# A change to a kernel

A Trainium2 kernel in raw Bass. Each change is traced through the code before it is run; then its result is given, and at the end why.

## The inputs

From the reference program:

~~~python
D_MODEL = 1024
BATCH = 1
SEQ = 256
DEPTH = 2
N_A_LAYERS = DEPTH // 2
N_B_LAYERS = DEPTH - N_A_LAYERS
N_SUBLAYERS = 3
GLA_HEADS = 4
GLA_DK = D_MODEL // 2 // GLA_HEADS
GLA_DV = D_MODEL // GLA_HEADS
GLA_GATE_RANK = 16
GLA_TAU = 16.0
GLA_CHUNK = 64
MLA_HEADS = 8
QK_NOPE = 128
QK_ROPE = 64
V_HEAD = 128
KV_LORA = 256
Q_LORA = 384
ROPE_THETA = 10000.0
Q_BLOCK = 128
D_FF = 2816
EPS = 1e-6
MAX_POS_OFFSET = 1024
N_MIXERS = 2
N_CONV_LAYERS = (DEPTH + N_MIXERS - 1) // N_MIXERS
N_ATTN_LAYERS = DEPTH // N_MIXERS
CONV_WIDTH = 3
ATT_HEADS = 8
ATT_HEAD_DIM = D_MODEL // (2 * ATT_HEADS)
PEER_HEADS = 8
PEER_KEYS = 128
PEER_N_EXPERTS = PEER_KEYS * PEER_KEYS
PEER_TOPK = 16
PEER_QK_DIM = 256
PEER_HALF = PEER_QK_DIM // 2
PEER_CHUNK = 128
DEEPNORM_ALPHA = (2.0 * DEPTH) ** 0.25
DEEPNORM_BETA = (8.0 * DEPTH) ** -0.25
LN_EPS = 1e-5
_drawn_inputs = setup_inputs
def setup_inputs(seed=0):
    out = dict(first_inputs(seed))
    for name, value in second_inputs(seed + 1).items():
        if name != "x":
            out[name + "_2"] = value
    return out
def setup_inputs(seed=0):
    import zlib
    import numpy as np
    out = dict(_drawn_inputs(seed))
    spreads = {}
    factors = {'kv_cond_b': 6.726, 'mla_g_q': 3.668, 'attn_subln_g_2': 22.784}
    for name, (base, spread) in spreads.items():
        noise = np.random.default_rng([zlib.crc32(name.encode()), seed]).standard_normal(out[name].shape)
        drawn = base * np.exp(spread * noise) if base else spread * noise
        out[name] = __import__('jax').numpy.asarray(drawn.astype(out[name].dtype))
    for name, factor in factors.items():
        out[name] = (out[name] * factor).astype(out[name].dtype)
    return out
~~~

## The kernel

This version passes the check below. Parts that the changes do not touch are left out, as marked.

~~~python
from contextlib import ExitStack
import numpy as np
import concourse.bass as bass
from concourse import mybir
F32 = mybir.dt.float32
I32 = mybir.dt.int32
U32 = mybir.dt.uint32
ALU = mybir.AluOpType
ACT = mybir.ActivationFunctionType
AX = mybir.AxisListType.X
P = 128
T = 256
TB = T // P
D = 1024
KD = D // P
HALF = 512
FF = 2816
FT = FF // P
EPS = 1e-6
LN_EPS = 1e-5
GH, GDK, GDV, GRANK, GTAU, CH = 4, 128, 256, 16, 16.0, 64
NCH = T // CH
MH, NOPE, ROPE, VH, KVL, QL = 8, 128, 64, 128, 256, 384
THETA = 10000.0
AH, ADH = 8, 64
PH, PK, NK = 8, 16, 128
NSLOT = PH * PK
ALPHA = 4.0 ** 0.25
LAMBDA_INIT = 0.8 - 0.6 * float(np.exp(-0.3))
NEG = -3.0e38
MISC = 10
RING = 4
ARENA = 14608
HALVES = 3
PAIRS = 8
GROUP = 2
STEPS = NSLOT // GROUP
CHUNKS = 24
KEYS_UNIT, LAST_QUERY, SCORE_UNIT = 2, (11, 12, 17, 18, 20, 21, 26, 27), ((5, 8, 16, 25), (13, 19, 22, 28))
CHOSEN = (1, 2, 4, 6, 3, 5, 7, 8)
CONV_HOME, CONV_B_UNITS = (0, 1, 2, 3, 0, 1, 2, 3, 0, 1, 2, 1, 2, 1), 12
FIRST_GROUPS = 4
FIRST_CHUNKS, FIRST_UNITS, BLOCK_UNITS = 8, 29, 35
CHUNK_UNIT = (2, 3, 4, 5, 6, 7, 8, 9, 10, 11, 13, 14, None, None, None, None, 23, 24, 25, 27, 28, 30, 31, 33)
TURN_UNIT = (12, 15, 16, 17)
BLOCK_KEYS_UNIT, BLOCK_SCORE_UNIT = 22, (26, 29, 32, 34)
STAGES = [("ffn", 0), ("gla", 0), ("ffn", 1), ("kv", 0), ("ffn", 2), ("mla", 0), ("ffn", 3),
          ("conv", 0)]
UNITS = {"ffn": 4 + FT, "gla": 4 + 1 + 2 + 2 + 4 + 4 + 2 + 2 + 2 + 2 + 6 + 4 + 4,
         "kv": 4 + 2 + 2 + 4 + 4, "mla": 4 + 2 + 2 + 4 + 2 + 2 + 3 * 8,
         "conv": 4 + 1 + 12}
LOADS = {"ffn": 11 + 6, "gla": 7 + 2, "kv": 3, "mla": 3 + 2, "conv": 6 + 1 + 2 + 5}
MOD_ROWS = {"kv": 2}
def pieces_of(n, lo, hi):
    return [(n, j) for j in range(lo, hi)]
BESIDE = {0: pieces_of(0, 4, 6) + pieces_of(1, 0, 6) + pieces_of(2, 0, 4) + pieces_of(3, 0, 4),
          2: pieces_of(2, 4, 6) + pieces_of(4, 0, 4) + pieces_of(5, 4, 6) + pieces_of(5, 0, 4) + pieces_of(8, 2, 4),
          4: pieces_of(4, 4, 6) + pieces_of(6, 0, 4) + pieces_of(7, 0, 4) + pieces_of(9, 0, 4),
          6: pieces_of(6, 4, 6) + pieces_of(7, 4, 6) + pieces_of(8, 4, 6) + pieces_of(9, 4, 6) + pieces_of(8, 0, 2)
          + pieces_of(10, 0, 6)}
PIECES = [piece for n in (0, 2, 4, 6) for piece in BESIDE[n]]
ROWS = ((0, 2), (1, 2), (2, 2), (5, 2), (4, 2), (6, 2), (7, 2), (8, 2), (9, 2), (8, 0), (8, 1), (10, 0), (10, 1), (10, 2))
class Turn:
    def __init__(self):
        self.n = 0
    def next(self, k=1):
        self.n += k
        return self.n
class Stage:
    def __init__(self, n, kind, which, unit, load, mod):
        self.n, self.kind, self.which = n, kind, which
        self.u, self.w, self.m = unit, load, mod
        self.mods = 2 * MOD_ROWS.get(kind, 3)
def plan(upto):
    stages, u, w, m = [], 0, 0, 0
    for n, (kind, which) in enumerate(STAGES[:upto]):
        stages.append(Stage(n, kind, which, u, w, m))
        u += UNITS[kind]
        w += LOADS[kind]
        m += stages[-1].mods
    return stages
def build(nc, a, out, upto=len(STAGES)):
    stages = plan(upto)
    with ExitStack() as ctx:
        _program(nc, ctx, a, out, stages)
def _program(nc, ctx, a, out, stages):
    def sb(name, shape, dt=F32):
        return ctx.enter_context(nc.sbuf_tensor(name, shape, dt))
    def sem(name):
        return ctx.enter_context(nc.semaphore(name))
    ring = sb("ring", [P, RING, 4096])
    mring = sb("mring", [P, 2, 4, HALF])
    macc = sb("macc", [P, 2, HALF])
    brow = sb("brow", [P, 2, HALF])
    M = sb("M", [P, 2, 3, D])
    x = sb("x", [P, TB, D])
    h = sb("h", [P, TB, D])
    hT = sb("hT", [P, KD, T])
    arena = sb("arena", [P, ARENA])
    ident = sb("ident", [P, P])
# ... lines 101 to 107 stand in the diff
    gout = sb("gout", [P, 256])
    lamt = sb("lamt", [P, 4 * ADH])
    sums, roots = small[:, 40:42], small[:, 42:44]
    stats = small[:, 128:160]
    lam2, neg_lam = small[:, 2:4], small[:, 4:5]
    eps6, eps5 = small[:, 0:1], small[:, 1:2]
    lnst = small[:, 16:40].rearrange("p (b s n) -> p b s n", b=2, s=2)
    lnag = small[:, 44:48].rearrange("p (b n) -> p b n", b=2)
    def view(off, *dims):
        n = int(np.prod(dims))
        assert off + n <= ARENA
        v = arena[:, off:off + n]
        if len(dims) == 2:
            return v.rearrange("p (a b) -> p a b", a=dims[0])
        if len(dims) == 3:
            return v.rearrange("p (a b c) -> p a b c", a=dims[0], b=dims[1])
        return v
    cb = view(6144, KD, P)
    actT = view(0, FT, T)
    sg = view(FT * T, 2, T)
    knT = view(6144, MH, T)
    vmla = view(8192, TB, D)
    krT = view(10240, 2, T)
    g_q, g_k = view(0, GH, T), view(1024, GH, T)
    g_la = view(2048, TB, 512)
    g_eu = view(2048, GH, T)
    g_b = view(3072, GH, T)
    g_tmp = view(3072, TB, 512)
    g_ktok = view(3072, TB, 512)
    g_junk = view(3072, 8, GDV)
    g_eb, g_en = view(4096, GH, T), view(5120, GH, T)
    g_v, g_r = view(6144, TB, D), view(8192, TB, D)
    g_att = view(10240, TB, GH, P)
    g_st = view(0, NCH - 1, GH, GDV)
    g_low = view(11264, T)
    g_wup = view(11520, 512)
    brs = arena[0:1, 12032:12544]
    m_c, m_cT = view(0, TB, QL), view(768, 3, T)
    m_qr, m_qrT = view(1536, TB, 512), view(2560, 4, T)
    m_qnT = view(3584, MH, T)
    m_p = arena[:, 10752:11776].rearrange("p (s h t) -> p s h t", s=2, h=2)
    m_pT = view(11776, 2, 4, P)
    m_t = view(12800, 4, T)
    m_mask = view(13824, 2 * P)
    kv_c, kv_cT = view(0, TB, KVL), view(512, 2, T)
    kv_r = view(1024, TB, P)
    kv_raw = view(1280, TB, KVL + ROPE)
    ln = arena[:, 12560:14608].rearrange("p (v n) -> p v n", v=2)
    ln_rows = [ln, arena[:, 4096:6144].rearrange("p (v n) -> p v n", v=2)]
    c_gb, c_gc, c_z = view(0, KD, T), view(2048, KD, T), view(4096, KD, T + 2)
    c_w = view(6288, 24)
    M_at = arena[:, 6400:9472].rearrange("p (v n) -> p v n", v=3)
    M_p1 = arena[:, 9472:12544].rearrange("p (v n) -> p v n", v=3)
    t_sc = view(0, 16, NK), view(2048, 16, NK)
    t_v = view(2048, TB, D)
    t_qT = M_at[:, 1, :].rearrange("p (s a t) -> p s a t", s=2, a=4)
    t_skT, t_sk = [macc[:, 1, i * 2 * P:(i + 1) * 2 * P].rearrange("p (s t) -> p s t", s=2) for i in range(2)]
    t_cand_rows = M[:, 0, 2, 0:512].rearrange("p (h n) -> p h n", h=2)
    t_cand = M[:, 0, 2, 0:512].rearrange("p (h i j) -> p h i j", h=2, i=PK)
    M1 = M[:, 1].rearrange("p v n -> p (v n)")
    t_sc_first = [M1[:, 0:2048].rearrange("p (n k) -> p n k", n=16), t_sc[1]]
    half_rows = [mring[:, 0], mring[:, 1], M1[:, 0:2048].rearrange("p (k n) -> p k n", k=4)]
    t_k = M1[:, 0:2048].rearrange("p (h t) -> p h t", h=AH)
    t_q = M1[:, 2048:3072].rearrange("p (h t) -> p h t", h=AH)
    t_max = small[:, 144:160].rearrange("p (s v a) -> p s v a", s=2, v=2)
    p_iota = small[:, 48:64]
    p_dots, p_gel = small[:, 64:64 + PAIRS], small[:, 80:80 + PAIRS]
    p_w = small[:, 112:112 + PAIRS]
    p_diag = sb("p_diag", [P, PAIRS, P])
    given_cols = brow[:].rearrange("p v n -> p (v n)")[:, 0:376]
    cond_row = [M[:, 0, 0, :], p_diag[:].rearrange("p n t -> p (n t)")]
# ... lines 179 to 185 stand in the diff
    s_si = gains[:, 64:128].bitcast(U32).rearrange("p (g k) -> p g k", g=4)
    s_sf = gains[:, 128:192].rearrange("p (g k) -> p g k", g=4)
    s_ts = gains[:, 192:224].rearrange("p (h k) -> p h k", h=2)
    s_pos, s_ij = gains[:, 224:256].bitcast(U32), gains[:, 256:288].bitcast(U32)
    s_if = gains[:, 288:320]
    s_e = gains[:, 320:384].rearrange("p (s n) -> p s n", s=2)
    s_sum = gains[:, 384:386]
    s_g = gout[:].rearrange("p (b n) -> p b n", b=TB)
    s_idx = lamt[:].bitcast(U32)
    s_oh = macc[:, 0, :].rearrange("p (n k) -> p n k", k=PK)
    invf = sb("invf", [P, ROPE // 2])
    cw24 = sb("cw24", [24, P])
    psF = ctx.enter_context(nc.psum_tensor("psF", [P, TB, D], F32))
    psW = [ctx.enter_context(nc.psum_tensor(f"psW{i}", [P, HALF], F32)) for i in range(3)]
    psM = ctx.enter_context(nc.psum_tensor("psM", [P, HALF], F32))
    w_loaded = [sem(f"w_loaded{i}") for i in range(RING)]
    w_used = sem("w_used")
# ... lines 203 to 208 stand in the diff
    late_rows_loaded = sem("late_rows_loaded")
    ln_loaded = sem("ln_loaded")
    conv_ln_loaded = sem("conv_ln_loaded")
    misc_loaded = sem("misc_loaded")
    c_loaded = sem("c_loaded")
    x_loaded = sem("x_loaded")
    cb_ready = sem("cb_ready")
    keys_loaded = sem("keys_loaded")
    m_reduced = sem("m_reduced")
    unit_full = sem("unit_full")
    unit_stored = sem("unit_stored")
    x_ready = sem("x_ready")
    h_ready = sem("h_ready")
    root_ready = sem("root_ready")
    var_ready = sem("var_ready")
    const_ready = sem("const_ready")
    cact_ready = sem("cact_ready")
    gate_ready = sem("gate_ready")
    act_input_ready = sem("act_input_ready")
    act_result_ready = sem("act_result_ready")
    yT_ready = sem("yT_ready")
    att_ready = sem("att_ready")
    dve_step = sem("dve_step")
    act_step = sem("act_step")
    pool_step = sem("pool_step")
    state_ready = sem("state_ready")
    idx_ready = sem("idx_ready")
    first_used = sem("first_used")
    a_full = sem("a_full")
    a_stored = sem("a_stored")
    d_full = sem("d_full")
    d_stored = sem("d_stored")
    chunk_loaded = [sem(f"chunk_loaded{i}") for i in range(5)]
    o_used = sem("o_used")
    values_ready = sem("values_ready")
    x_done = sem("x_done")
    first_loaded = [sem(f"first_loaded{i}") for i in range(5)]
    cols_loaded = sem("cols_loaded")
    col_stored = sem("col_stored")
    cond_loaded = sem("cond_loaded")
    cond_ready = sem("cond_ready")
    feature_ready = sem("feature_ready")
    first_summed = sem("first_summed")
    pair_loaded = [sem(f"pair_loaded{i}") for i in range(PAIRS)]
    dot_done = sem("dot_done")
    v_used = sem("v_used")
    w_ready = sem("w_ready")
    gelu_ready = sem("gelu_ready")
    diag_ready = sem("diag_ready")
    stored = sem("stored")
    chunk_homes = [mring[:, 0].rearrange("p k n -> p (k n)"), mring[:, 1].rearrange("p k n -> p (k n)"),
                   arena[:, 0:2048], arena[:, 4096:6144], M[:, 0, 0:2].rearrange("p v n -> p (v n)")]
    def kept(n):
        return n >= FIRST_CHUNKS and (n - FIRST_CHUNKS) % CHUNKS == 0
    def passed(n):
        return n - FIRST_CHUNKS - ((n - FIRST_CHUNKS - 1) // CHUNKS + 1)
    def chunk_home(n):
        return 4 if kept(n) else n % 4 if n < FIRST_CHUNKS else passed(n) % 2
    def chunk_count(n):
        return 1 if kept(n) else n // 4 + 1 if n < FIRST_CHUNKS else 2 + passed(n) // 2 + 1
    last = stages[-1]
    ffn3, conv7 = stages[6:8]
    front_units = conv7.u + UNITS["conv"]
    peer8, attn9, peer10 = Stage(8, "peer", 0, 0, 0, 0), Stage(9, "attn", 0, 0, 0, 0), Stage(10, "peer", 1, 0, 0, 0)
    every = stages + [peer8, attn9, peer10]
    def pair(s):
# ... lines 275 to 319 left out
            yield [(flat(i + 6, 4096), a["conv_in_t"][0])], st.u + 11
            for j in range(2):
                yield [(flat(i + 7 + j, 4096), a["out_t"][2, j])], None
            for j in range(1, 6):
                yield [(flat(i + 8 + j, 4096), a["conv_in_t"][j])], st.u + 11 + j
    loads = [l for st in stages for l in stage_loads(st)]
    assert len(loads) == last.w + LOADS[last.kind]
    landed, so_far = [], [0] * RING
    for i, l in enumerate(loads):
        so_far[home_of(i)] += 16 * len(l[0])
        landed.append(so_far[home_of(i)])
    before_in_slot = [max((k for k in range(i) if home_of(k) == home_of(i)), default=None) for i in range(len(loads))]
    outputs = [sum(l[1] is None for l in loads[:i + 1]) for i in range(len(loads))]
    def x_count(n):
        return TB * (1 + sum(s.kind != "kv" for s in stages[:n]))
    def h_count(n):
        return TB * sum(2 if s.kind == "gla" else 1 for s in stages[:n])
    def slot_free(eng, i):
        if loads[i][1] is None:
            eng.wait_ge(w_used, outputs[i])
        else:
            eng.wait_ge(unit_full, loads[i][1] + 1)
    def unit_bank(u):
        if conv7.u + CONV_B_UNITS <= u and u % 3 < 2:
            return psF[:, 1, (u % 3) * HALF:(u % 3 + 1) * HALF]
        return psW[u % 3][:]
    def output_done(eng, st, b):
        if b == 0:
            eng.wait_ge(first_ready, sum(s.kind != "kv" for s in stages[:st.n + 1]))
        else:
            eng.wait_ge(w_used, outputs[st.w + LOADS[st.kind] - 1])
    def col_count(st):
        return 4 + 2 * (PIECES.index((st.n, 3)) + 1) if st.n else 4
    def halves_done(st, unit):
        return min(2 * len(BESIDE[st.n]), max(unit - 1, 0) * 4 // 3)
    def have_weights(eng, i):
        eng.wait_ge(m_loaded[i % HALVES], 16 * (i // HALVES + 1))
    def modulation_weights(eng, i):
        if i >= 2:
            w = a["mod_t"][i - 2]
        else:
            w = a["row_t"][0, :, 2048 * i:2048 * (i + 1)]
        eng.dma_start(half_rows[i % HALVES].rearrange("p k n -> p (k n)"), w).then_inc(m_loaded[i % HALVES], 16)
    def first_row(n):
        return ring[:, n, 0:8 * HALF].rearrange("p (k n) -> p k n", k=8)
    def first_weights(eng, n):
        for q in range(2):
            eng.dma_start(ring[:, n, 2048 * q:2048 * (q + 1)], a["row_t"][n, :, 2048 * q:2048 * (q + 1)])\
                .then_inc(first_loaded[n + q if n == 3 else n], 16)
    def row_done(r):
        n, kind = ROWS[r]
        return PIECES.index((n, 2 * kind + 1))
    def row_target(n, kind):
        if n >= 9:
            return (M_at, M_p1)[n - 9][:, kind]
        if n == 8:
            return M_at[:, 0] if kind == 2 else M[:, 0, kind]
        return M[:, n % 2, 2]
    def row_landed(n, kind):
        if n >= 9 or (n == 8 and kind == 2):
            return late_rows_loaded
        return next_rows_loaded if n == 8 else g_loaded[n % 2]
    late_rows = sum(n >= 9 or (n == 8 and kind == 2) for n, kind in ROWS)
    def norm_rows(eng, n, landed):
        i, m = divmod(n - 7, 2)
        for j, name in enumerate(("ln_g_2", "ln_b_2")):
            eng.dma_start(ln_rows[n == 9][:, j, :], a[name][i, m:m + 1, :].to_broadcast([P, D])).then_inc(landed, 16)
# ... lines 387 to 399 stand in the diff
    block = ctx.enter_context(nc.Block())
    @block.sync
    def _(sp):
        def fill(i):
            if before_in_slot[i] is not None:
                slot_free(sp, before_in_slot[i])
            for d, s in loads[i][0]:
                sp.dma_start(d, s).then_inc(w_loaded[home_of(i)], 16)
        for i, name in enumerate(("c", "c_2")):
            sp.dma_start(cvec[:, i, :], a[name].rearrange("o (p k) -> p (o k)", p=P)).then_inc(c_loaded, 16)
        sp.dma_start(given_cols, a["mod_cols"]).then_inc(cols_loaded, 16)
        first_weights(sp, 1)
        sp.dma_start(x[:], a["x"].rearrange("o (b p) n -> p (o b) n", p=P)).then_inc(x_loaded, 16)
        first_weights(sp, 2)
        first_weights(sp, 3)
        fill(0)
        for row, name in zip(cond_row, ("c", "c_2")):
            sp.dma_start(row, a[name].to_broadcast([P, D])).then_inc(cond_loaded, 16)
        sp.dma_start(small[:, 8:10].bitcast(I32), a["positions"].rearrange("o (b p) -> p (o b)", p=P),
                       allow_slow_non_contiguous=True).then_inc(misc_loaded, 16)
        sp.dma_start(g_wup[0:GRANK, :], a["gla_w_gate_up"][0]).then_inc(misc_loaded, 16)
        sp.dma_start(brs, a["gla_b_gate"]).then_inc(misc_loaded, 16)
        sp.dma_start(gout[:], a["gla_g_out"].to_broadcast([P, GDV])).then_inc(misc_loaded, 16)
        sp.dma_start(lamt[:], a["attn_lambda_2"].rearrange("o a b -> o (a b)").to_broadcast([P, 4 * ADH]))\
            .then_inc(misc_loaded, 16)
        for t, name in ((g_kv, "mla_g_kv"), (invf[:], "inv_freq")):
            sp.dma_start(t, a[name].rearrange("(o n) -> o n", o=1).to_broadcast([P, t.shape[1]]))\
                .then_inc(misc_loaded, 16)
        for t, name in ((g_ql, "mla_g_q"), (g_sub, "attn_subln_g_2")):
            sp.dma_start(t, a[name].to_broadcast([P, t.shape[1]])).then_inc(misc_loaded, 16)
        sp.dma_start(cw24[:], a["conv_w_2"].rearrange("o w (k p) -> (o w k) p", p=P)).then_inc(misc_loaded, 16)
        def keys(which):
            sp.dma_start(t_sk, a["peer_sub_keys_2"][which].rearrange("s n d -> n s d")).then_inc(keys_loaded, 16)
        sp.wait_ge(first_summed, 1)
        fill(1)
        sp.wait_ge(first_used, 1)
        fill(2)
        sp.wait_ge(first_summed, 2)
        fill(3)
        def chunk(n, c):
            if n in (2, 3):
                sp.wait_ge(yT_ready, 10)
            elif 4 <= n < FIRST_CHUNKS:
                sp.wait_ge(a_full, LAST_QUERY[n - 4] + 1)
            elif kept(n):
                sp.wait_ge(a_full, LAST_QUERY[0] + 1)
            elif n >= FIRST_CHUNKS:
                done = n - 2 - FIRST_CHUNKS
                if kept(n - 1) or kept(n - 2):
                    done -= 1
                if done < 0:
                    sp.wait_ge(a_full, LAST_QUERY[FIRST_CHUNKS - 4 + passed(n)] + 1)
                elif CHUNK_UNIT[done % CHUNKS] is None:
                    sp.wait_ge(o_used, 4 * (done // CHUNKS) + done % CHUNKS - 11)
                else:
                    sp.wait_ge(a_full, FIRST_UNITS + BLOCK_UNITS * (done // CHUNKS) + CHUNK_UNIT[done % CHUNKS] + 1)
            sp.dma_start(chunk_homes[chunk_home(n)], a["tail_w_2"][c]).then_inc(chunk_loaded[chunk_home(n)], 16)
        for st in stages:
            for j in range(RING if st.n == 0 else 0, LOADS[st.kind]):
                if st is conv7 and j == 9:
                    sp.wait_ge(m_reduced, 2)
                    keys(0)
                    sp.wait_ge(m_used, 2 * len(PIECES) + 2)
                    for c in range(2):
                        chunk(c, c)
                fill(st.w + j)
        for c in range(2, FIRST_CHUNKS):
# ... lines 467 to 486 left out
    def pool_gathers(pool):
        rows = a["peer_uv_2"].rearrange("l e n -> (l e) n")
        for n in range(4 * NSLOT):
# ... lines 490 to 498 left out
            pool.indirect_dma_start(
                out=pair(n % PAIRS), out_offset=None, in_=rows,
# ... lines 501 to 503 left out
    def _(pool):
# ... lines 505 to 528 left out
        for n, piece in enumerate(PIECES + [None] * 4):
# ... lines 530 to 540 left out
            if written < len(ROWS) and row_done(written) <= n - 2:
                write_row(pool, written)
                written += 1
        for r in range(spread, len(ROWS)):
# ... lines 545 to 549 left out
    def _(pe):
# ... lines 551 to 1014 left out
        def rows(phase, g):
# ... lines 1016 to 1049 left out
        def first_groups():
            for g in range(3):
                rows(0, g)
            query(2, 0)
            rows(0, 3)
# ... lines 1055 to 1223 left out
        def tail():
            beside = [first_queries(), attend(0), attend(1), iter(())]
            first_groups()
            for phase in range(4):
                for g in range(0 if phase else FIRST_GROUPS, STEPS):
                    rows(phase, g)
# ... lines 1230 to 1237 left out
        for st in stages:
# ... lines 1239 to 1241 left out
    def _(act):
# ... lines 1243 to 1311 left out
        def store_a(dst, src, scale=1.0):
            u = a_units.n
            act.wait_ge(a_full, u + 1)
            act.activation(dst, src(psW[u % 2]), ACT.Copy, scale=scale).then_inc(a_stored, 1)
# ... lines 1316 to 1327 left out
        def modulated_a(b):
            for g in range(2):
                u = a_units.n
                act.wait_ge(a_full, u + 1)
                for j in range(4):
                    k = 4 * g + j
                    ins = act.activation(hT[:, k, b * P:(b + 1) * P], psW[u % 2][:, j * P:(j + 1) * P], ACT.Identity,
                                         scale=col[:, 9, 1, k:k + 1], bias=col[:, 9, 0, k:k + 1])
# ... lines 1336 to 1345 left out
        def rows(phase, g):
# ... lines 1347 to 1384 left out
        def first_groups():
            for g in range(3):
                rows(0, g)
            query(2, 0)
            rows(0, 3)
# ... lines 1390 to 1444 left out
        def attend(b):
# ... lines 1446 to 1454 left out
            def turned_weights(j):
                dst = brow[:, j % 2, :].rearrange("p (h k t) -> p h k t", h=2, k=2)[:, :, 0:b + 1, :]
                store_a(dst, lambda ps: ps[:].rearrange("p (h k t) -> p h k t", h=2, k=2)[:, :, 0:b + 1, :])
# ... lines 1458 to 1524 left out
            for i in range(1, 4):
                yield from pause(clock, 43 + 7 * i)
                chosen_exp()
        def finish_first():
            clock = Turn()
            yield from pause(clock, 2)
            root(0)
        def tail():
            beside = [first_queries(), attend(0), attend(1), finish_first()]
            queries_ahead()
            first_groups()
            for phase in range(4):
                for g in range(0 if phase else FIRST_GROUPS, STEPS):
                    rows(phase, g)
                    next(beside[phase], None)
                for _ in beside[phase]:
                    pass
            root(1)
        act.wait_ge(c_loaded, 32)
        act.activation(cact[:], cvec[:], ACT.Silu).then_inc(cact_ready, 1)
        table = {"ffn": ffn, "gla": gla, "kv": kv, "mla": mla, "conv": conv}
        act.wait_ge(const_ready, 1)
        def x_roots(st, b):
            if st.n < 7:
                if st.n == 0:
                    act.wait_ge(x_loaded, 16)
                else:
                    act.wait_ge(x_ready, x_count(st.n) - TB + b + 1)
                root_mean_square(st, x[:, b, :], b)
        for b in range(TB):
            x_roots(stages[0], b)
        act.wait_ge(cond_loaded, 32)
        for row in cond_row:
            act.activation(row, row, ACT.Silu).then_inc(cond_ready, 1)
        def tables():
            act.wait_ge(act_input_ready, t_in.next())
            act.activation(rope[:], rope[:], ACT.Sin).then_inc(act_result_ready, 1)
            act.activation(lam2, lam2, ACT.Exp).then_inc(act_result_ready, 1)
        for st in stages:
            table[st.kind](st)
            if st.n == 0:
                tables()
            for b in range(1 if st.kind == "mla" else 0, TB):
                if st.kind not in ("kv", "conv"):
                    output_done(act, st, b)
                    root_mean_square(st, psF[:, b, :], b)
                if st.n < 6:
                    x_roots(stages[st.n + 1], b)
        tail()
    @block.vector
    def _(dve):
        t_step, t_act, t_root, t_var = Turn(), Turn(), Turn(), Turn()
        def link(ins):
            ins.then_inc(dve_step, 1)
            dve.wait_ge(dve_step, t_step.next())
        def full(u):
            dve.wait_ge(unit_full, u + 1)
            return unit_bank(u)
        def store(u, dst, src):
            full(u)
            dve.tensor_copy(dst, src).then_inc(unit_stored, 1)
            return u + 1
        def from_act(k=1):
            dve.wait_ge(act_result_ready, t_act.next(k))
        halves_taken = Turn()
        def half_step():
            n, q = divmod(halves_taken.n, 2)
# ... lines 1592 to 1598 stand in the diff
            for t in range(2):
                ins = dve.scalar_tensor_tensor(w[:, t, :], w[:, t, :], 1.0, cond_row[st.n >= 7], ALU.mult, ALU.mult,
                                               accum_out=dst[:, t:t + 1])
            ins.then_inc(m_used, 1)
            dve.wait_ge(m_used, i + 1)
            ins = dve.tensor_tensor(dst, dst, col_bias[:, st.n, kind, k:k + 2], ALU.add)
            if kind == 1 and st.n < 7:
                link(ins)
                ins = dve.tensor_tensor(dst, dst, col_gain[:, st.n, k:k + 2], ALU.mult)
            if kind == 2 and st.n < 7:
                link(ins)
                ins = dve.scalar_tensor_tensor(dst, dst, 0.5 if st.kind == "ffn" else 1.0, col_post[:, st.n, k:k + 2],
# ... lines 1611 to 1616 stand in the diff
            ins = dve.tensor_tensor(dst, sums, col_bias[:, st.n, kind, half], ALU.add)
            if kind == 1 and st.n < 7:
                link(ins)
                ins = dve.tensor_tensor(dst, dst, col_gain[:, st.n, half], ALU.mult)
            ins.then_inc(col_stored, 1)
        def store_first(n):
            if n == 0:
                dve.wait_ge(m_used, 2)
            elif n == 2:
                dve.wait_ge(first_used, 1)
            else:
                dve.wait_ge(m_reduced, n // 2 + 1)
            ps = psF[:, n // 2, (n % 2) * HALF:(n % 2 + 1) * HALF]
            if n % 2:
                store_columns(stages[0], n, ps[:, 0:4])
                return
            picked = small[:, 64 + 4 * (n // 2):68 + 4 * (n // 2)]
            for c in range(4):
                ins = dve.scalar_tensor_tensor(arena[:, c * P:(c + 1) * P], ps[:, c * P:(c + 1) * P], 1.0, ident[:],
                                               ALU.mult, ALU.mult, accum_out=picked[:, c:c + 1])
            link(ins)
            store_columns(stages[0], n, picked)
        def store_modulated(st, u, b):
            dve.wait_ge(col_stored, col_count(st))
            for g in range(2):
                ps = full(u)
                for j in range(4):
                    k = 4 * g + j
                    ins = dve.tensor_scalar(hT[:, k, b * P:(b + 1) * P], ps[:, j * P:(j + 1) * P],
                                            col[:, st.n, 1, k:k + 1], col[:, st.n, 0, k:k + 1], ALU.mult, ALU.add)
                    ins.then_inc(unit_stored if j == 3 else feature_ready, 1)
                u += 1
            return u
        def store_block(u, b):
            for g in range(2):
                ps = psW[u % 3][:].rearrange("p (j t) -> p j t", j=4)
                u = store(u, hT[:, 4 * g:4 * g + 4, b * P:(b + 1) * P], ps)
            return u
        def store_turned(u):
            for b in range(TB):
                u = store_block(u, b)
            return u
        def prepare(st, b):
            if st.n < 7:
                dve.wait_ge(root_ready, t_root.next())
                link(dve.reciprocal(roots[:, b:b + 1], roots[:, b:b + 1]))
                dve.tensor_scalar(h[:, b, :], x[:, b, :], roots[:, b:b + 1], None, ALU.mult).then_inc(h_ready, 1)
            elif st.n == 8:
                dve.wait_ge(next_rows_loaded, 32)
                dve.wait_ge(x_ready, x_count(st.n) - TB + b + 1)
                prepare_block(b, M[:, 0])
        def finish(st, b):
            par = st.n % 2
            dve.wait_ge(g_loaded[par], gates_loaded[st.n])
            if st.n < 7:
                dve.wait_ge(root_ready, t_root.next())
                link(dve.reciprocal(roots[:, b:b + 1], roots[:, b:b + 1]))
                link(dve.scalar_tensor_tensor(h[:, b, :], psF[:, b, :], roots[:, b:b + 1], M[:, par, 2, :],
                                              ALU.mult, ALU.mult))
                dve.tensor_tensor(x[:, b, :], x[:, b, :], h[:, b, :], ALU.add).then_inc(x_ready, 1)
                return
            output_done(dve, st, b)
            norm_sums(b, M[:, par, 2, :])
            normalise(b, 0).then_inc(x_ready, 1)
        def norm_sums(b, gate):
            link(dve.tensor_tensor(h[:, b, :], psF[:, b, :], gate, ALU.mult))
# ... lines 1683 to 1687 left out
        def normalise(b, loaded):
# ... lines 1689 to 1692 left out
            rows = ln_rows[loaded == 2]
            dve.wait_ge(var_ready, t_var.n)
            link(dve.scalar_tensor_tensor(x[:, b, :], x[:, b, :], lnag[:, b, 0:1], rows[:, 0, :],
# ... lines 1696 to 1698 left out
            return dve.scalar_tensor_tensor(x[:, b, :], x[:, b, :], roots[:, b:b + 1], rows[:, 1, :],
                                            ALU.mult, ALU.add)
        def ffn(st):
# ... lines 1702 to 1717 left out
            while halves_taken.n < sum(2 * len(BESIDE[n]) for n in BESIDE if n <= st.n):
# ... lines 1719 to 1728 left out
        def gla(st):
# ... lines 1730 to 1734 left out
            for j in range(4):
                dst = g_v if j < 2 else g_r
                for b in range(1 if j == 0 else 0, TB):
                    u = store(u, dst[:, b, (j % 2) * HALF:(j % 2 + 1) * HALF], psW[u % 3][:])
# ... lines 1739 to 1801 left out
        def rotate(dst, src, b, heads, tmp):
            cs = [rope[:, i, b, :].unsqueeze(1).to_broadcast([P, heads, ROPE // 2]) for i in range(2)]
            x1, x2 = src[:, :, 0:ROPE // 2], src[:, :, ROPE // 2:ROPE]
            y1, y2 = dst[:, :, 0:ROPE // 2], dst[:, :, ROPE // 2:ROPE]
# ... lines 1806 to 1845 left out
        def mla(st):
# ... lines 1847 to 1862 left out
            for g in range(TB):
                raw = m_t[:, 2 * g:2 * g + 2, :].rearrange("p a (h c) -> p (a h) c", c=ROPE)
                dst = m_qr[:, g, :].rearrange("p (h c) -> p h c", c=ROPE)
                tmp = h[:, g, 0:512].rearrange("p (a h c) -> p a h c", a=2, h=MH)
                rotate(dst, raw, g, MH, tmp).then_inc(yT_ready, 1)
# ... lines 1868 to 1884 left out
            for s in range(8):
# ... lines 1886 to 1893 left out
                dst = m_pT[:, s % 2].rearrange("p (h k) t -> p h k t", h=2)[:, :, 0:b + 1, :]
                u = store(u, dst, src)
# ... lines 1896 to 1905 left out
        def conv(st):
# ... lines 1907 to 1950 left out
            for g in range(FIRST_GROUPS):
                rows(0, g)
# ... lines 1953 to 2007 left out
        def rows(phase, g):
# ... lines 2009 to 2039 left out
                dve.wait_ge(d_stored, d_units.n)
                dve.reduce_max(t_max[:, j % 2, 0, :], p.rearrange("p h s t -> p (h s) t")[:, :, 0:n], AX, negate=True)\
                    .then_inc(act_input_ready, 1)
            def combined(j):
                p = arena[:, (j % 2) * 1024:(j % 2 + 1) * 1024].rearrange("p (h s t) -> p h s t", h=2, s=2)
                r = t_max[:, j % 2, 1, :]
                from_act()
                link(dve.reciprocal(r, r))
                for hh in range(2):
                    ins = dve.tensor_scalar(p[:, hh, 1, 0:n], p[:, hh, 1, 0:n], r[:, 2 * hh + 1:2 * hh + 2], neg_lam,
                                            ALU.mult, ALU.mult)
                link(ins)
                for hh in range(2):
                    ins = dve.scalar_tensor_tensor(p[:, hh, 0, 0:n], p[:, hh, 0, 0:n], r[:, 2 * hh:2 * hh + 1],
                                                   p[:, hh, 1, 0:n], ALU.mult, ALU.add)
                ins.then_inc(att_ready, 1)
            o, ps = h[:, b, :], psF[:, b, :]
            ov, pv = o.rearrange("p (a t) -> p a t", a=AH), ps.rearrange("p (a t) -> p a t", a=AH)
            yield from pause(clock, 2)
            dve.wait_ge(v_used, (b + 1) * NSLOT)
            dve.wait_ge(late_rows_loaded, 16 * late_rows)
            norm_sums(b, M_at[:, 0, :])
            yield from pause(clock, 3)
            finish_block(b, 2 * b + 1, 1)
            for j in range(4):
                yield from pause(clock, 13 + 2 * j)
                biased(j)
                yield from pause(clock, 14 + 2 * j)
                combined(j)
            yield from pause(clock, 24)
            dve.wait_ge(values_ready, b + 1)
            link(dve.tensor_copy(o, ps))
            link(dve.tensor_tensor(o, o, ps, ALU.mult))
            dve.tensor_reduce(stats[:, 0:8], ov, AX, ALU.add).then_inc(act_input_ready, 1)
            yield from pause(clock, 25)
            from_act()
            link(dve.reciprocal(stats[:, 0:8], stats[:, 0:8]))
            link(dve.tensor_tensor(ov, pv, stats[:, 0:8].unsqueeze(2).to_broadcast([P, AH, P]), ALU.mult))
            dve.scalar_tensor_tensor(ov, ov, 1.0 - LAMBDA_INIT, g_sub.unsqueeze(1).to_broadcast([P, AH, P]),
                                     ALU.mult, ALU.mult).then_inc(h_ready, 1)
            yield from pause(clock, 31)
            dve.wait_ge(o_used, 4 * (b + 1))
            norm_sums(b, M_at[:, 2, :])
            yield from pause(clock, 32)
            finish_block(b, 2 * b + 2, 2)
            yield from pause(clock, 33)
            prepare_block(b, M_p1)
            yield from pause(clock, 38)
            for j in range(4):
                yield from choose(2 + b, j, t_sc[0], base + BLOCK_SCORE_UNIT[j])
        def finish_first():
            clock = Turn()
            yield from pause(clock, 2)
            dve.wait_ge(v_used, 3 * NSLOT)
            norm_sums(0, M_p1[:, 2, :])
            yield from pause(clock, 3)
            normalise(0, 3).then_inc(x_done, 1)
        def tail():
            beside = [first_choices(), attend(0), attend(1), finish_first()]
            for phase in range(4):
                for g in range(0 if phase else FIRST_GROUPS, STEPS):
                    rows(phase, g)
                    next(beside[phase], None)
                for _ in beside[phase]:
                    pass
            dve.wait_ge(v_used, 4 * NSLOT)
            norm_sums(1, M_p1[:, 2, :])
# ... lines 2107 to 2112 stand in the diff
        dve.tensor_scalar(col_bias[:, :, 1, :], col_bias[:, :, 1, :], 1.0, None, ALU.add)
        dve.tensor_scalar(col_bias[:, 7:11, 2, :], col_bias[:, 7:11, 2, :], 1.0, None, ALU.add)
        def sum_first(n):
            dve.wait_ge(first_loaded[n], 16 if n == 3 else 32)
            w, acc = first_row(n), macc[:, n // 2, :]
            link(dve.tensor_scalar(acc, w[:, 0, :], cact[:, 0, 0:1], None, ALU.mult))
            for k in range(1, KD):
                if n == 3 and k == 4:
                    dve.wait_ge(first_loaded[4], 16)
                ins = dve.scalar_tensor_tensor(acc, w[:, k, :], cact[:, 0, k:k + 1], acc, ALU.mult, ALU.add)
                if k < KD - 1:
                    link(ins)
            ins.then_inc(first_summed, 1)
        sum_first(1)
        dve.wait_ge(x_loaded, 16)
        dve.sem_inc(x_ready, TB)
        dve.wait_ge(const_ready, 1)
        store_first(0)
        store_first(1)
        for b in range(TB):
            prepare(stages[0], b)
        sum_first(3)
        store_first(2)
        store_first(3)
        table = {"ffn": ffn, "gla": gla, "kv": kv, "mla": mla, "conv": conv}
        store_modulated(stages[0], stages[0].u, 0)
        def tables():
            dve.wait_ge(misc_loaded, 16 * MISC)
            posf, ang, kk = small[:, 10:12], view(7168, TB, 32), view(7232, 2, 64)
            rv = rope[:].rearrange("p s b c -> p s (b c)")
            angf = arena[:, 7168:7232]
            link(dve.tensor_copy(posf, small[:, 8:10].bitcast(I32)))
            for b in range(TB):
                ins = dve.tensor_scalar(ang[:, b, :], invf[:], posf[:, b:b + 1], None, ALU.mult)
            link(ins)
            magic = 1.5 * 2.0 ** 23
            for s in range(2):
                ins = dve.tensor_scalar(kk[:, s, :], angf, 1.0 / (2 * np.pi), 0.25 * (1 - s), ALU.mult, ALU.add)
            link(ins)
            link(dve.tensor_scalar(kk, kk, magic, None, ALU.add))
            link(dve.tensor_scalar(kk, kk, -magic, None, ALU.add))
            link(dve.scalar_tensor_tensor(rv, kk, -6.28125, angf.unsqueeze(1).to_broadcast([P, 2, 64]), ALU.mult, ALU.add))
            c2 = 0.00193500518798828125
            link(dve.scalar_tensor_tensor(rv, kk, -c2, rv, ALU.mult, ALU.add))
            link(dve.scalar_tensor_tensor(rv, kk, -(2 * np.pi - 6.28125 - c2), rv, ALU.mult, ALU.add))
            link(dve.tensor_scalar(rv[:, 0, :], rv[:, 0, :], np.pi / 2, None, ALU.add))
            link(dve.tensor_scalar(rv, rv, 3.1415925, -3.1415925, ALU.min, ALU.max))
            lv = lamt[:].rearrange("p (a b c) -> p a b c", a=2, b=2)
            lp = view(7424, 2, ADH)
            link(dve.tensor_tensor(lp, lv[:, :, 0, :], lv[:, :, 1, :], ALU.mult))
            dve.tensor_reduce(lam2, lp, AX, ALU.add).then_inc(act_input_ready, 1)
            from_act(2)
            link(dve.tensor_tensor(neg_lam, lam2[:, 1:2], lam2[:, 0:1], ALU.subtract))
            link(dve.tensor_scalar(neg_lam, neg_lam, -LAMBDA_INIT, None, ALU.add))
        for st in stages:
            table[st.kind](st)
            if st.n == 0:
                tables()
            for b in range(TB if st is not conv7 else 0):
                if st.kind != "kv" and (b or st.kind != "mla"):
                    finish(st, b)
                if b or st.kind not in ("kv", "mla"):
                    prepare(every[st.n + 1], b)
                if b == 0:
                    store_modulated(stages[st.n + 1], stages[st.n + 1].u, 0)
        tail()
_INS = ["x", "c", "positions", "cond_b", "norm_g", "gla_w_gate_up", "gla_b_gate", "gla_g_out", "mla_g_kv", "mla_g_q",
        "c_2", "ada_b_2", "ln_g_2", "ln_b_2", "conv_w_2", "attn_lambda_2", "attn_subln_g_2", "peer_sub_keys_2"]
def kernel(**inputs):
# ... lines 2182 to 2231 left out
    for name, v in given.items():
        arrays[f"in_{name}_dram"] = v
        args[name] = nc.dram_tensor(f"in_{name}_dram", v.shape, mybir.dt.from_np(v.dtype), kind="ExternalInput").ap()
    args["rows"] = nc.dram_tensor("modulation_rows", (len(ROWS), D), F32, kind="Internal").ap()
# ... lines 2236 to 2239 left out
~~~

## The check

Each version is built for the chip and then run in the instruction-level simulator with its race detector on. The run must end, and the outputs must be finite and agree with the reference within bounds. A version can fail by a data race, a semaphore race, a deadlock, NaN or inf, wrong values, a read of memory that it has not written, or a refusal by the build. The simulator fills memory that was never written with NaN and refuses most reads of bytes that still belong to an earlier tile.

## Change 1, to the kernel above

~~~diff
--- before.py
+++ after.py
@@ -101,7 +101,7 @@
     ones = sb("ones", [P, P])
     cvec = sb("cvec", [P, 2, KD])
     cact = sb("cact", [P, 2, KD])
-    small = sb("small", [P, 424])
+    small = sb("small", [P, 416])
     rope = sb("rope", [P, 2, TB, ROPE // 2])
     tri = sb("tri", [P, P])
     dist = sb("dist", [P, 2 * P])
@@ -179,7 +179,9 @@
     col_bias = given_cols[:, 0:264].rearrange("p (n v k) -> p n v k", n=11, v=3)
     col_gain = given_cols[:, 264:320].rearrange("p (n k) -> p n k", n=7)
     col_post = given_cols[:, 320:376].rearrange("p (n k) -> p n k", n=7)
-    col = small[:, 160:424].rearrange("p (n v k) -> p n v k", n=11, v=3)
+    col = small[:, 160:320].rearrange("p (n v k) -> p n v k", n=10, v=2)
+    row_col = small[:, 320:352]
+    row_turned_cols = small[:, 352:416].rearrange("p (s n) -> p s n", s=2)
     gains = sb("gains", [P, KVL + QL + 2 * ADH])
     g_kv, g_ql, g_sub = gains[:, 0:KVL], gains[:, KVL:KVL + QL], gains[:, KVL + QL:]
     s_sv = gains[:, 0:64].rearrange("p (g k) -> p g k", g=4)
@@ -203,6 +205,7 @@
     first_ready = sem("first_ready")
     m_loaded = [sem(f"m_loaded{i}") for i in range(HALVES)]
     m_used = sem("m_used")
+    row_turned = sem("row_turned")
     row_written = sem("row_written")
     g_loaded = [sem(f"g_loaded{i}") for i in range(2)]
     next_rows_loaded = sem("next_rows_loaded")
@@ -387,13 +390,13 @@
     gate_before = {2: 0, 4: 2, 5: 1, 6: 4, 7: 5}
     gates_loaded = {0: 16, 2: 32, 4: 48, 6: 64, 1: 16, 5: 32, 7: 48}
     def write_row(eng, r):
-        n, kind = ROWS[r]
-        eng.wait_ge(col_stored, 4 + 2 * (row_done(r) + 1))
-        eng.dma_start(a["rows"][r, :].rearrange("(k p) -> p k", p=P), col[:, n, kind, :],
-                      allow_slow_non_contiguous=True).then_inc(row_written, 16)
+        eng.wait_ge(row_turned, r + 1)
+        row = a["rows"][r, :].rearrange("(k q i) -> q k i", q=4, i=32)
+        for q in range(4):
+            eng.dma_start(row[q], row_turned_cols[32 * q:32 * q + KD, r % 2, :]).then_inc(row_written, 16)
     def spread_row(eng, r):
         n, kind = ROWS[r]
-        eng.wait_ge(row_written, 16 * (r + 1))
+        eng.wait_ge(row_written, 64 * (r + 1))
         if kind == 2 and n in gate_before:
             eng.wait_ge(x_ready, x_count(gate_before[n] + 1))
         eng.dma_start(row_target(n, kind), a["rows"][r:r + 1, :].to_broadcast([P, D])).then_inc(row_landed(n, kind), 16)
@@ -1592,7 +1595,8 @@
             half_column(halves_taken.n + 2, every[PIECES[n][0]], PIECES[n][1], q)
         def half_column(i, st, j, q):
             kind, k = j // 2, 4 * (j % 2) + 2 * q
-            dst = col[:, st.n, kind, k:k + 2]
+            as_row = (st.n, kind) in ROWS
+            dst = row_col[:, k:k + 2] if as_row else col[:, st.n, kind, k:k + 2]
             dve.wait_ge(cond_ready, 2)
             have_weights(dve, i)
             w = half_rows[i % HALVES].rearrange("p (t k) n -> p t (k n)", t=2)
@@ -1611,6 +1615,13 @@
                                                ALU.mult, ALU.mult)
             ins.then_inc(col_stored, 1)
             halves_taken.next()
+            if as_row and k == KD - 2:
+                r = ROWS.index((st.n, kind))
+                dve.wait_ge(col_stored, 4 + halves_taken.n)
+                if r >= 2:
+                    dve.wait_ge(row_written, 64 * (r - 1))
+                dve.transpose(row_turned_cols[:, r % 2, :], row_col).then_inc(row_turned, 1)
+                dve.wait_ge(row_turned, r + 1)
         def store_columns(st, j, sums):
             kind, half = j // 2, slice(4 * (j % 2), 4 * (j % 2) + 4)
             dst = col[:, st.n, kind, half]
@@ -2107,6 +2118,7 @@
             normalise(1, 3).then_inc(x_done, 1)
         d_units = Turn()
         t_gate = Turn()
+        dve.memset(row_col, 0.0)
         dve.wait_ge(cact_ready, 1)
         dve.tensor_copy(cb, cact[:, 0, :].unsqueeze(2).to_broadcast([P, KD, P])).then_inc(cb_ready, 1)
         dve.wait_ge(cols_loaded, 16)
~~~

### Trace

1. Hunks in order.
 - `small` shrinks from 424 to 416 columns.
 - `col` becomes 10x2x8 at 160:320, `row_col` is 320:352, and `row_turned_cols` is 352:416 as two 32-column slots.
 - A new semaphore `row_turned` appears.
 - `write_row` waits on `row_turned` and issues four DMAs of [8,32], so `row_written` grows by 64 per row. `spread_row` waits on 64*(r+1).
 - `half_column` sends the kinds named in `ROWS` to `row_col`. After the fourth half of such a kind, it transposes into slot r % 2.
 - A memset of `row_col` is placed at the start of the vector stream.

2. Space and bounds. 160+160 = 320, 320+32 = 352 and 352+64 = 416, so the views tile `small` exactly and `small` shrinks by 32 bytes per partition. Does any use of `col` exceed n=9 or kind=1?
 - `modulated_a` uses `col[:, 9, 1, ..]` and `col[:, 9, 0, ..]`, which fit.
 - `store_columns` runs for j 0..3 of stage 0, so kinds 0 and 1.
 - In `half_column`, kind 2 occurs for n = 0,1,2,4,5,6,7,8,9,10, and each of these is in `ROWS`. Stage 3 has only pieces 0..3. For n=10, all three kinds are in `ROWS`.
 - Consequently `col[:, st.n, kind, ..]` is never indexed outside its shape on the printed lines.
 - Kinds (8,0) and (8,1) now go to `row_col`. Stage 8 is prepared from `M[:, 0]`, not from `col`.

3. Layout of the transpose. Input and output are both [128,32] fp32 in SBUF. The Trainium skill describes the vector transpose as independent 32x32 blocks. Block q gives out[32q+k, i] = in[32q+i, k]. The DMA takes partitions 32q..32q+7 and 32 columns. In DRAM, `"(k q i) -> q k i"` names element 128k+32q+i, the same element as the old `"(k p) -> p k"` with p = 32q+i. Source and destination are both [8,32], each run is contiguous, and the values agree.

4. Initialisation of `row_col`. Columns 8..31 are read by the transpose and come only from `dve.memset(row_col, 0.0)`. Columns 0..7 are rewritten by four halves, at k = 0,2,4,6. The memset is followed by many linked vector instructions, such as those of `sum_first(1)`, whose completion is waited for. The vector queue is strict FIFO, so the memset has ended by the first transpose. No unwritten byte is read.

5. Same-engine order at the transpose. `store_columns` has incremented `col_stored` four times, and each half adds one. After `halves_taken.next()` the count is 4+halves_taken.n, and the wait names that value. With four halves finished for (0,2), halves_taken.n = 4 and the wait is 8. After the transpose, `dve.wait_ge(row_turned, r + 1)` stops the next half from overwriting `row_col` too early, provided the semaphore's count before this transpose is r.

6. That proviso requires transposes to occur in the order of `ROWS`. Do they? `half_column` is fed by `PIECES[n]`, so the order is that of `BESIDE`.
 - Stage 0 group, 16 pieces: (0,4),(0,5), then (1,0)..(1,5), (2,0)..(2,3), (3,0)..(3,3). Rows completed: (0,2) at piece 1, r=0; (1,2) at piece 7, r=1.
 - Stage 2 group, from piece 16: (2,4),(2,5) are 16,17 and give r=2. (4,0..3) are 18..21. (5,4),(5,5) are 22,23 and give r=3. (5,0..3) are 24..27. `pieces_of(8, 2, 4)` gives (8,2),(8,3) at 28,29.
 - Pieces 28,29 are kind 1 of stage 8. `ROWS` reads (0,2),(1,2),(2,2),(5,2),(4,2),(6,2),(7,2),(8,2),(9,2),(8,0),(8,1),..., so `ROWS.index((8, 1))` is 10.

7. Semaphore values by hand.
 - r=0: no `row_written` wait; `row_turned` becomes 1; wait 1.
 - r=1: becomes 2; wait 2.
 - r=2: waits `row_written` >= 64, then becomes 3.
 - r=3: waits >= 128, then becomes 4.
 - At piece 29, q=1, k=6: halves_taken.n = 60 and the wait on `col_stored` is 64, which is met. r=10, so the next wait is `row_written` >= 64*9 = 576.

8. Can 576 arrive? `row_written` is incremented only in `write_row`, by 64 per row, so nine rows must be written, r=0..8. The printed Pool loop calls `write_row(pool, written)` in ascending order. Row 4 waits for `row_turned` >= 5. The vector engine has turned only four rows and stands before the fifth transpose. Row 4 itself is (4,2), pieces (4,4),(4,5) of the stage 4 group, later on the same vector queue. `row_written` can therefore reach at most 256. Even without that wait, `row_turned` would be 5 while `dve.wait_ge(row_turned, 11)` asks for 11. The cycle is closed: vector waits on Pool, Pool waits on vector.

9. Is piece 29 surely executed through this branch? `ffn` drains `while halves_taken.n < sum(...)` for `BESIDE` keys up to st.n. For st.n=2 this demands 2*(16+14) = 60 halves, so half 59 is taken by the end of stage 2. `as_row` is true for (8,1), and k = 4*1+2 = 6 = KD-2. No schedule avoids it.

10. Reuse of slots before that point. At r=2 the wait `row_written` >= 64 is meant to say that row 0's four DMAs have landed, but row 1's four DMAs increment the same semaphore. If both rows' DMAs are in flight, a mixture can reach 64. The skill warns against sharing one semaphore among in-flight DMAs. Whether Pool spreads row 0, and so waits for 64, before writing row 1 lies in omitted lines, so that stays possible only.

11. Weighing. Layout, bounds and initialisation hold. A semaphore race at r=2 or r=3 is conceivable but depends on unprinted Pool lines. The mismatch between `ROWS` order and `PIECES` order is certain: at (8,1) the vector engine waits for 576 while at most 256 can come. The forecast is a deadlock in the first sandwich stage numbered 2.

Verdict before the run: it deadlocks (chance of passing: 3 in 100).

### Result

The version deadlocked.

~~~text
DeadlockException: Deadlock detected!
simulate(): machine quiescent with 19 timeline(s) still parked — deadlock:
  Core 0: DVE waits for PL, PL waits for DVE.
  Core 0: DVE is stuck at I-12988 (StreamTran
~~~

## Trying a fix

Steps 6 to 8 found it: the cut message's DVE, parked at a StreamTran, is the fifth transpose, for `(8, 1)`, wanting `row_written` 576; Pool cannot supply it. Turning and writing need one order. `ROWS` alone breaks it, so `(8, 1)` moves behind `(5, 2)`.

~~~diff
--- before.py
+++ after.py
@@ -60,5 +60,5 @@
           + pieces_of(10, 0, 6)}
 PIECES = [piece for n in (0, 2, 4, 6) for piece in BESIDE[n]]
-ROWS = ((0, 2), (1, 2), (2, 2), (5, 2), (4, 2), (6, 2), (7, 2), (8, 2), (9, 2), (8, 0), (8, 1), (10, 0), (10, 1), (10, 2))
+ROWS = ((0, 2), (1, 2), (2, 2), (5, 2), (8, 1), (4, 2), (6, 2), (7, 2), (8, 2), (9, 2), (8, 0), (10, 0), (10, 1), (10, 2))
 class Turn:
     def __init__(self):
~~~

The fourteen completion pieces now ascend: 1, 7, 17, 23, 29, 31, 45, 47, 49, 51, 53, 55, 57, 59. Each transpose waits only for the row two places earlier, and the gate counts keep their order. The new risk is the earlier spread into `M[:, 0, 1]`, for which no printed front stage has a use. Omitted Pool lines may depend on an index, or let two row writes fly together. Passing is likely. Chance of passing: 77 in 100.

The patched version passed the check.

The pass bears out that `(8, 1)`, turned fifth but listed eleventh in `ROWS`, closed the cycle. It does not show why the earlier spread into `M[:, 0, 1]` is safe, since the Pool conditions for it are omitted; the patched version was not run on a chip. The patch cures the fault and keeps the transposes, the two slots and the four row writes whole. It gives up only the late write and spread of that row. No other printed place had to change for the check to pass.

## Why change 1 failed

The slot wait and `row_turned` both count rows, so a row's index must equal the number of rows already turned. The rule comes from the code: `half_column` takes that index from `ROWS`, while the Vector queue follows `PIECES`. The old `write_row` waited on `col_stored` with `row_done(r)`, a count taken from `PIECES`, and each row kept its own columns of `col`, so a row finished early did no harm. A chip would hang too (not run), since the same semaphore waits can never be met.

The trace in hindsight. The forecast before the first run was right, and steps 6 to 8 decided it. Step 9 rested partly on the omitted body of the `ffn` loop and step 10 on omitted Pool lines. The deadlock confirms that the transpose is reached. In the patched version, where two rows' DMAs share `row_written` as in step 10's doubt, the detector reported no race.

To carry over. When a count-based handshake takes its index from a table, list the producer's real completion order beside that table and compare every entry, above all the ones whose pieces are scheduled early.
